# Two-layer trunk with attention, gated linear attention and convolution branches

A Trainium2 kernel in Tile, and a series of changes to it. Each change is traced through the code, then its result is given.

The kernel runs two layers whose projections stream weight units through a four-slot `raw` ring into hi/lo `F32R` pairs, and TensorE sums three partial products per block in PSUM. `pair_units` and `pair_steps` compute two column blocks with seven products: `prep_sums` and `prep_s1` rewrite the raw weights in place between the splits `prep_p`, `prep_a`, `prep_s1` and `prep_d`. In these splits ScalarE makes the hi half at once, and the subtract for the lo half is a deferred closure that `finish` calls. At build time `advance` places loads and preparations in code order among the steps, using `follows`, `wait` and the caps in `AHEAD`. Semaphores then follow the reads and writes in that code order, while rings such as `M`, `H` and `L` hand out slots.

## The inputs

The reference program's inputs, by name, type and shape:

~~~text
x: float32 [1, 512, 1024]
c: float32 [1, 1024]
ctx: float32 [1, 256, 1024]
c_ctx: float32 [1024]
w_ada: float32 [2, 1024, 3072]
b_ada: float32 [2, 3072]
g_pre: float32 [2, 1024]
g_post: float32 [2, 1024]
w_in: float32 [2, 1024, 12832]
conv_w: float32 [2, 3, 1024]
q_norm_g: float32 [2, 128]
k_norm_g: float32 [2, 128]
w_decay_fwd: float32 [2, 16, 512]
b_decay_fwd: float32 [2, 512]
w_decay_bwd: float32 [2, 16, 512]
b_decay_bwd: float32 [2, 512]
gla_norm_g: float32 [2, 256]
w_br_conv: float32 [2, 1024, 1024]
w_br_attn: float32 [2, 1024, 1024]
w_br_gla: float32 [2, 1024, 1024]
b_gate: float32 [2, 3072]
w_out: float32 [2, 1024, 1024]
~~~

## The kernel

This version passes the check below. Parts that the changes do not touch are left out, as marked.

~~~python
from contextlib import ExitStack
import numpy as np
import concourse.bass as bass
import concourse.tile as tile
from concourse import mybir
from concourse._compat import with_exitstack
F32 = mybir.dt.float32
F32R = mybir.dt.float32r
BF16 = mybir.dt.bfloat16
U8 = mybir.dt.uint8
AF = mybir.ActivationFunctionType
ALU = mybir.AluOpType
AX = mybir.AxisListType
P = 128
D = 1024
NK = D // P
NLAT, NCTX = 512, 256
NT = NLAT + NCTX
DEPTH = 2
HD = 128
DVH = 256
EPS = 1e-6
SCALE = HD ** -0.5
O_CB, O_CC, O_CX, O_CZ = 0, 1024, 2048, 3072
O_Q, O_K, O_V, O_ZA = 4096, 5120, 5376, 5632
O_GQ, O_GK, O_GV, O_RF, O_ZG, O_MG = 6656, 7168, 7680, 8704, 8736, 9760
V_PRE, V_ADA, V_GATE, V_CONV, V_DF, V_DB, V_GN, V_N = 0, 8, 24, 48, 72, 76, 80, 82
PARTS = ((0, 0), (0, 1), (1, 0))
RAW_BUFS, HL_BUFS = 4, 4
LOAD_NS = 3500.0
SETTLE_NS = 2500.0
REST_NS = 1000.0
AHEAD = {"raw": RAW_BUFS, "G": 5, "hl": HL_BUFS, "wo": 4, "s1": 1, "now": 99, "none": 99}
HN, NQ = NT // 2, 3
SLACK = {
# ... lines 36 to 44 left out
class Unit:
    def __init__(self, load, prep=None, ring="raw", out="hl", ns=1460.0):
        self.load, self.prep, self.ring, self.out, self.ns = load, prep, ring, out, ns
        self.raw = self.val = None
        self.until = self
        self.follows, self.wait = None, 0.0
        self.done, self.prepped, self.split, self.rest = -1e9, False, False, None
class Step:
    def __init__(self, fn, units=(), cost=1.0, lat=0.0, opens=()):
        self.fn, self.units, self.cost, self.lat, self.opens = fn, list(units), cost, lat, opens
def weave(main, side):
    total, want = sum(s.cost for s in main), sum(s.lat for s in side)
    scale = total / max(want, 1e-9)
    out, i, done, need = [], 0, 0.0, 0.0
    for s in side:
        need += s.lat * scale
        while i < len(main) and done + 1e-6 < need:
            done += main[i].cost
# ... lines 63 to 67 left out
def trunk(ctx, tc, T, out):
    nc = tc.nc
    pool = ctx.enter_context(tc.tile_pool(name="pool", bufs=1))
    psum = ctx.enter_context(tc.tile_pool(name="psum", bufs=1, space=bass.MemoryType.PSUM))
    dram = ctx.enter_context(tc.tile_pool(name="dram", bufs=1, space=bass.MemoryType.DRAM))
    ctx.enter_context(tc.manual_schedule())
    def H(dt=F32, name="h"):
        return pool.tile([P, NT], dt, tag="H", bufs=16, name=name)
    def G(dt=F32, name="g"):
        return pool.tile([P, NT], dt, tag="G", bufs=13, name=name)
    def M(dt=F32, name="m"):
        return pool.tile([P, NT], dt, tag="M", bufs=2, name=name)
    def L(dt=F32, name="l"):
        return pool.tile([P, 512], dt, tag="L", bufs=3, name=name)
    def small(shape, name, bufs=2, dt=F32):
        return pool.tile(list(shape), dt, tag=name, bufs=bufs, name=name)
    def psA():
        return psum.tile([P, 1024], F32, tag="A", bufs=2, name="psA")
    def psB():
        return psum.tile([P, 512], F32, tag="B", bufs=4, name="psB")
    mm, act, dve, pl = nc.tensor.matmul, nc.scalar, nc.vector, nc.gpsimd
    load = nc.sync.dma_start
    def tt(o, a, b, op, e=dve):
        e.tensor_tensor(out=o, in0=a, in1=b, op=op)
    def sub_parts(hi, lo, src):
        act.copy(out=hi, in_=src)
        tt(lo, src, hi.bitcast(F32), ALU.subtract)
    def halves(hi, lo, src):
        act.copy(out=hi, in_=src)
        return lambda: tt(lo, src, hi.bitcast(F32), ALU.subtract)
    ident = pool.tile([P, P], F32, name="ident")
    masks = pool.tile([P, 7, P], U8, name="masks")
    one = pool.tile([P, 1], F32, name="one")
    mhalf = pool.tile([P, 1], F32, name="mhalf")
    cst = pool.tile([P, NK, 32], F32, name="cst")
    mod = pool.tile([P, 512], F32, name="mod")
    def new_raw():
        return pool.tile([P, 1024], F32, tag="raw", bufs=RAW_BUFS, name="raw")
    def tr(o, i, n=P):
        nc.tensor.transpose(o, i, ident[:n, :n])
    def rstd_of(ms, n):
        r = small([P, 12], "rstd", bufs=3)[:, :n]
        tt(r, ms, mhalf.to_broadcast([P, n]), ALU.pow, pl)
        return r
    def mean_eps(ss, n, count):
        ms = small([P, 12], "ms", bufs=3)[:, :n]
        dve.tensor_scalar(out=ms, in0=ss, scalar1=1.0 / count, scalar2=EPS, op0=ALU.mult, op1=ALU.add)
        return ms
    def square_sum(x, ss):
        junk = small([P, 512], "junk", bufs=1, dt=BF16)
        act.activation(out=junk[:, :x.shape[-1]], in_=x, func=AF.Square, accum_out=ss)
    def exp_table():
        act.activation(out=small([P, 1], "tiny", bufs=1), in_=one, func=AF.Exp)
    def unit(w, cols, k0, nk, split=True):
        n = nk * sum(c[1] for c in cols)
# ... lines 123 to 130 left out
    def split_unit(u, n, nk):
        hl = pool.tile([P, 2, 1024], F32R, tag="hl", bufs=HL_BUFS, name="hl")
        u.val = [hl[:, s, :n].rearrange("p (k c) -> p k c", k=nk) for s in range(2)]
        return halves(hl[:, 0, :n], hl[:, 1, :n], u.raw[:, :n])
    def unit_a(w, c0):
        return unit(w, [(c0, P)], 0, NK)
    def units_b(w, cols):
        return [unit(w, cols, 0, 4), unit(w, cols, 4, 4)]
    def new_h():
        return pool.tile([P, 2 * NT], F32R, tag="hT", bufs=NK, name="hT")
# ... lines 141 to 151 left out
    def src_h(kb, c):
        if kb in hTa:
            return [hTa[kb][:, s, c] for s in range(2)]
        if c.start < NLAT:
            return [hTl[kb][:, s, c] for s in range(2)]
        return [hTc[kb][:, s, c.start - NLAT:c.stop - NLAT] for s in range(2)]
    def h_block(kb, tb, s):
        return hTl[kb][:, s, tb * P:(tb + 1) * P] if tb < 4 else hTc[kb][:, s, (tb - 4) * P:(tb - 3) * P]
    def gemm_a(ps, w, src, kbs=range(NK)):
        for kb in kbs:
            for i, (a, s) in enumerate(PARTS):
                for c, p in ps:
                    mm(p, lhsT=w[a][:, kb, :], rhs=src(kb, c)[s], start=(kb == 0 and i == 0), stop=(kb == NK - 1 and i == 2))
    def gemm_b(ps, u2, tb, second=False):
        for kb in range(NK):
            w = u2[kb // 4].val
            for i, (a, s) in enumerate(PARTS):
                mm(ps, lhsT=h_block(kb, tb, a), rhs=w[s][:, kb % 4, :], start=(kb == 0 and i == 0),
                   stop=(kb == NK - 1 and i == 2))
    def col_steps(u, src, ntok, evac, before=None, side=False):
# ... lines 172 to 175 left out
        def piece(i):
            if i == 0:
                if side:
                    A = psA()
# ... lines 180 to 188 left out
    TX = [{}, {}, {}, {}, {}]
    def pair_units(wa, ca, wb, cb):
        raws, val = [], {}
        def start(u, w, c0):
            u.raw = new_raw()
            load(out=u.raw.rearrange("p (k c) -> p k c", k=NK), in_=w[:, c0:c0 + P].rearrange("(k p) c -> p k c", p=P))
            raws.append(u.raw)
        def blocks(raw, k):
            return raw[:, :NQ * 256].rearrange("p (q two c) -> p q two c", q=NQ, two=2)[:, :, k, :]
        def split(name, n, raw):
            hl = pool.tile([P, 2, 1024], F32R, tag="hl", bufs=HL_BUFS, name="hl")
            val[name] = lambda kb: [hl[:, s, kb * P:(kb + 1) * P] for s in range(2)]
            return halves(hl[:, 0, :n], hl[:, 1, :n], raw[:, :n])
        def prep_p(u):
            return split("p", 1024, raws[0])
        def prep_sums(u):
            a, b = raws
            r = slice(NQ * 256, 1024)
            tt(blocks(b, 0), blocks(b, 0), blocks(b, 1), ALU.add, pl)
            tt(blocks(a, 0), blocks(b, 0), blocks(a, 0), ALU.subtract, pl)
            tt(blocks(a, 1), blocks(a, 1), blocks(a, 0), ALU.subtract, pl)
            if NQ < 4:
                tt(a[:, r], a[:, r], b[:, r], ALU.subtract, pl)
        def prep_a(u):
            return split("a", 1024, raws[0])
        def prep_s1(u):
            a, b = raws
            s1 = pool.tile([P, 2, NQ * P], F32R, tag="s1", bufs=1, name="s1")
            v = lambda i: s1[:, i, :].rearrange("p (q c) -> p q c", q=NQ)
            val["s1"] = lambda q: [s1[:, s, q * P:(q + 1) * P] for s in range(2)]
            low = halves(v(0), v(1), blocks(b, 0))
            def rest():
                low()
                tt(blocks(b, 0), blocks(b, 1), blocks(a, 0), ALU.subtract, pl)
            return rest
        def prep_d(u):
            return split("d", 1024, raws[1])
        up = Unit(lambda u: start(u, wa, ca), prep_p)
        us = Unit(lambda u: start(u, wb, cb), prep_sums, out="none")
        ua = Unit(lambda u: None, prep_a, ring="none", ns=0.0)
        u1 = Unit(lambda u: None, prep_s1, ring="none", out="s1", ns=0.0)
        ud = Unit(lambda u: None, prep_d, ring="none", ns=0.0)
        up.until, us.until = u1, ud
        us.follows, u1.follows = up, ua
        ua.follows, ua.wait = us, 6000.0
        ud.follows, ud.wait = u1, 4000.0
        return up, us, ua, u1, ud, val
    def pair_steps(wa, ca, wb, cb, evac):
        up, us, ua, u1, ud, val = pair_units(wa, ca, wb, cb)
        st = {}
        qs, rest = range(NQ), range(2 * NQ, NK)
        half = lambda kb, t: [hTa[kb][:, s, t * HN:(t + 1) * HN] for s in range(2)]
        even, odd = [2 * q for q in qs], [2 * q + 1 for q in qs]
        lo, up_ = slice(0, HN), slice(HN, NT)
        def product(name, ks, xs, more=None):
            ps = psB()[:, :HN]
            todo = [(val[name](k), x) for k, x in zip(ks, xs)]
            if more is not None:
                todo += [(val[more[0]](k), half(k, more[1])) for k in rest]
            for j, (w_, x) in enumerate(todo):
                for z, (a, b) in enumerate(PARTS):
                    mm(ps, lhsT=w_[a], rhs=x[b], start=(j == 0 and z == 0), stop=(j == len(todo) - 1 and z == 2))
            return ps
        x = lambda i: [TX[i][q] for q in qs]
        def p1():
            st["ab"], st["cd"], st["c"] = M(name="ab"), M(name="cd"), H(name="c")
            ps = product("p", even, [half(k, 0) for k in even])
            act.copy(out=st["ab"][:, lo], in_=ps)
        def p2():
            ps = product("p", odd, [half(k, 0) for k in odd], ("p", 0))
            tt(st["c"][:, lo], ps, st["ab"][:, lo], ALU.add)
        def p6():
            ps = product("a", even, x(2))
            tt(st["ab"][:, up_], ps, st["ab"][:, lo], ALU.add)
        def p3():
            ps = product("a", odd, [half(k, 1) for k in odd], ("a", 1))
            tt(st["c"][:, up_], ps, st["ab"][:, up_], ALU.add)
        def p7():
            ps = product("d", even, x(3))
            tt(st["cd"][:, lo], ps, st["ab"][:, up_], ALU.add)
        def p5():
            ps = product("s1", qs, x(1), ("d", 1))
            tt(st["cd"][:, up_], ps, st["cd"][:, lo], ALU.add)
            tt(st["c"][:, up_], ps, st["c"][:, up_], ALU.add)
        def p4():
            ps = product("d", odd, x(4), ("d", 0))
            tt(st["cd"][:, lo], ps, st["cd"][:, lo], ALU.add)
            evac(st["c"], st["cd"])
        a, b = 3 * NQ * 173.0, (12 + 3 * (4 - NQ)) * 173.0 if NQ < 4 else 12 * 173.0
        return [Step(p1, [up, us], a), Step(p2, [up], b), Step(p6, [ua, u1], a), Step(p3, [ua], b), Step(p7, [ud], a),
                Step(p5, [u1, ud], b), Step(p4, [ud], b)]
    def small_vectors(l, vec, start=None):
        def fn():
# ... lines 282 to 293 left out
        def fn2():
            ps = psB()
            tr(ps[:, :V_N], vec["rows"], V_N)
            v = pool.tile([P, V_N], F32, tag="vec", bufs=2, name="vec")
# ... lines 298 to 302 left out
    def ada_vectors(vec, a):
        vec["a"] = a
        vec["sh"] = pool.tile([P, 2, NK], F32, tag="sh", bufs=2, name="sh")
        vec["sc"] = pool.tile([P, 2, NK], F32, tag="sc", bufs=2, name="sc")
    def ada_unit(l, cols, kb):
        def go(u):
            raw = new_raw()
            u.raw = [raw[:, :512], raw[:, 512:]]
            for j, c in enumerate(cols):
                load(out=u.raw[j], in_=T["w_ada"][l, kb * P:(kb + 1) * P, c:c + 512])
        return Unit(go)
    def ada_rows(l, cols, r0s):
        us = [ada_unit(l, cols, kb) for kb in range(NK)]
        n = len(r0s)
        def piece(i):
            ps = psB()
            for g, r0 in enumerate(r0s):
                for j in range(2):
                    rj = r0 + 32 * j
                    mm(ps[rj:rj + 32, :], lhsT=cst[:, n * i + g, :], rhs=us[n * i + g].raw[j], start=True, stop=True,
                       tile_position=(0, rj))
            rows = slice(r0s[0], r0s[-1] + 64)
            if i == 0:
                dve.tensor_copy(out=mod[rows, :], in_=ps[rows, :])
            else:
                tt(mod[rows, :], ps[rows, :], mod[rows, :], ALU.add)
        return [Step(lambda i=i: piece(i), us[n * i:n * i + n], 600.0, 2.0 * n) for i in range(NK // n)]
    def to_columns(vec, k0, nk, r0s, c0, rows):
        pt = psB()
# ... lines 332 to 345 left out
    def ada_half(l, hf, vec):
        steps = ada_rows(l, (hf * 512, D + hf * 512), (0, 64))
        return steps + [Step(lambda: to_columns(vec, 4 * hf, 4, (0, 64), 0, P), lat=3)]
    def ada_quarter(q, vec):
        r0, c0 = 64 * (q // 2), 256 * (q % 2)
        us, st = [], {}
        for k0, nk in ((0, 3), (3, 3), (6, 2)):
            def go(u, k0=k0, nk=nk):
                u.raw = [G(name="wada")[:, :nk * 256].rearrange("p (k c) -> p k c", k=nk) for _ in range(2)]
                for j in range(2):
                    load(out=u.raw[j], in_=T["w_ada"][0, k0 * P:(k0 + nk) * P, j * D + q * 256:j * D + (q + 1) * 256].rearrange(
                        "(k p) c -> p k c", p=P))
            us.append(Unit(go, None, "G", ns=730.0 * nk))
        def piece(i):
            if i == 0:
                st["ps"] = psB()
            for k in range(3 if i < 2 else 2):
                kb = 3 * i + k
                for j in range(2):
                    rj = r0 + 32 * j
                    mm(st["ps"][rj:rj + 32, :256], lhsT=cst[:, kb, :], rhs=us[i].raw[j][:, k, :],
                       start=(kb == 0), stop=(kb == NK - 1), tile_position=(0, rj))
            if i == 2:
                dve.tensor_copy(out=mod[r0:r0 + 64, c0:c0 + 256], in_=st["ps"][r0:r0 + 64, :256])
        return ([Step(lambda i=i: piece(i), [us[i]], 800.0) for i in range(3)],
                Step(lambda: to_columns(vec, 2 * q, 2, (r0,), c0, 64 if q < 2 else P)))
    def gate_rows(l):
        def fn():
            for src, op in ((T["b_ada"][l][2 * D:], ALU.add), (T["g_post"][l], ALU.mult)):
                t = L(name="gp")[64:128, :512]
                pl.memset(t, 0.0)
                for j in range(2):
                    load(out=t[32 * j:32 * j + 2, :], in_=src[j * 512:(j + 1) * 512].partition_broadcast(2))
# ... lines 379 to 386 left out
    def x_rows(l, tb, j):
        c = slice(j * 512, (j + 1) * 512)
        if tb >= 4:
            return T["ctx"][0, (tb - 4) * P:(tb - 3) * P, c]
        return (T["x"][0] if l == 0 else x1_dram)[tb * P:(tb + 1) * P, c]
    def sum_halves(ss):
        ms = mean_eps(ss[:, 0:1], 1, D)
        dve.scalar_tensor_tensor(out=ms, in0=ss[:, 1:2], scalar=1.0 / D, in1=ms, op0=ALU.mult, op1=ALU.add)
        return rstd_of(ms, 1)
    def make_h(kb, xns, t, vec, st):
# ... lines 397 to 411 left out
        else:
            act.activation(out=hf, in_=ps[:, :n], func=AF.Identity, bias=sh, scale=sc)
        act.copy(out=ht[:, 0, :], in_=hf)
        st[t, kb] = (hf, ht)
    def make_h_low(kb, t, st):
        hf, ht = st[t, kb]
        tt(ht[:, 1, :], hf, ht[:, 0, :].bitcast(F32), ALU.subtract,
           dve if t == 0 and (kb % 2 == 0 or "dve" in st) else pl)
    def attention(l, nq, u_dram, z_d=None, z_done=()):
        w = T["w_in"][l]
        S = []
        tab = {}
        slack = lambda name: SLACK[name][l]
        def tables(key):
# ... lines 426 to 430 left out
            load(out=Sn, in_=T["sin"].rearrange("(b p) d -> p b d", p=P))
            tt(C, C, g.unsqueeze(1).to_broadcast([P, 4, P]), ALU.mult, pl)
            gv = g.rearrange("p (a h d) -> p a h d", a=2, h=2)
            for b in range(4):
# ... lines 435 to 438 left out
        def rope_heads(st, key, nt, heads, first):
            C, Sn, g = tab[key]
            ms = mean_eps(st["ss"][:, :nt * heads], nt * heads, HD)
            st["r"] = rstd_of(ms, nt * heads)
# ... lines 443 to 462 left out
        def squares(st, ps, tbs, heads):
# ... lines 464 to 466 left out
            for h0 in range(0, n, 2):
                qv = sq[:, :2 * heads * P].rearrange("p (b c) -> p b c", b=2)
                act.activation(out=qv, in_=pv[:, h0:h0 + 2, :], func=AF.Square)
                dve.tensor_reduce(out=st["ss"][:, (tbs[0] + h0) * heads:(tbs[0] + h0 + 2) * heads],
                                  in_=sq[:, :2 * heads * P].rearrange("p (x d) -> p x d", d=P), axis=AX.X, op=ALU.add)
        def burst(us, st, tbs, heads, big):
            ps = psA() if big else psB()
            if "ps" not in st:
# ... lines 475 to 479 left out
        def burst_out(st, n, heads, extra=None):
            ps, tbs = st["ps"][n]
            if extra:
                extra(ps, tbs)
            squares(st, ps, tbs, heads)
        def transposed(xh, nt, hi, lo):
            ps = psA()
            for tb in range(nt):
                tr(ps[:, tb * P:(tb + 1) * P], xh[:, tb * P:(tb + 1) * P])
            sub_parts(hi[:, :nt * P], lo[:, :nt * P], ps[:, :nt * P])
        for g in range(2):
# ... lines 491 to 506 left out
            def k_tr(kv=kv, K=K):
                K["k"] = (G(F32R, name="kThi"), G(F32R, name="kTlo"))
                transposed(kv["xh"][0], 6, *K["k"])
            k_step = Step(k_tr, cost=650, lat=slack("k_tr"))
            for hp in range(2):
                h0 = g * 4 + hp * 2
                uq = units_b(w, [(O_Q + h0 * HD, 2 * HD)])
                Q = {}
# ... lines 515 to 525 left out
                def q_tr(j, Q=Q, nt=nt):
                    Q[j] = (G(F32R, name="qThi"), G(F32R, name="qTlo"))
                    transposed(Q["xh"][j], nt, *Q[j])
# ... lines 529 to 566 left out
                def normal(n):
                    k0 = 0 if n["tp"] < 2 else NLAT
                    for pe, sm, rs in n["pe"]:
                        dve.reciprocal(out=rs, in_=sm)
                        act.activation(out=pe[:, k0:], in_=pe[:, k0:], func=AF.Copy, scale=rs)
                def values(n, K=K, h0=h0):
# ... lines 573 to 580 left out
                    U = n["U"][:, :256]
# ... lines 582 to 594 left out
                        def sn(n=ns[i], f=scores, g_=normal):
                            f(n)
                            g_(n)
# ... lines 598 to 600 left out
    def gla(l, nq, u_dram, vec, sz, z_d=None, z_done=()):
# ... lines 602 to 604 left out
        S = []
        R = {}
# ... lines 607 to 613 left out
        def evac_r(ps, st):
            R["r"] = G(F32R, name="rT")
            ps = ps[0][1]
            act.copy(out=R["r"][:96, :], in_=ps[:96, :])
            tt(R["r"][32:64, :], ps[32:64, :], R["r"][32:64, :].bitcast(F32), ALU.subtract)
        def side_cols(u, ntok, evac, lat):
            steps = col_steps(u, src_h, ntok, evac, side=True)
            for i, s in enumerate(steps):
                s.lat = lat if i == 0 else 0.0
            return steps
# ... lines 624 to 626 left out
        heads = []
        def decay_weights(h, Hd):
            raw = L(name="wdr")[:96, :256].rearrange("p (d c) -> p d c", d=2)
            pl.memset(raw, 0.0)
            for d, name in enumerate(("w_decay_fwd", "w_decay_bwd")):
                for i in range(3):
                    r0 = 32 * i + 16 * d
                    load(out=raw[r0:r0 + 16, d, :], in_=T[name][l][:, h * P:(h + 1) * P])
            Hd["wraw"] = raw
# ... lines 636 to 641 left out
        def decays(h, Hd):
            Hd["dec"] = []
            for d in range(2):
# ... lines 645 to 648 left out
                e, a = G(name="e"), G(name="a")
                act.activation(out=e, in_=ps[:, :NT], func=AF.Abs, bias=b)
                dve.tensor_scalar(out=a, in0=ps[:, :NT], scalar1=b, scalar2=0.0, op0=ALU.add, op1=ALU.min)
                Hd["dec"].append((a, e))
            for a, e in Hd["dec"]:
                act.activation(out=e, in_=e, func=AF.Exp, scale=-1.0)
            for a, e in Hd["dec"]:
                act.activation(out=e, in_=e, func=AF.Ln, bias=one)
            for n in ("Sf", "Pb"):
                Hd[n] = G(name=n)
                pl.memset(Hd[n], 1.0)
        def decays2(Hd):
            for a, e in Hd["dec"]:
                tt(a, a, e, ALU.subtract)
            for a, e in Hd["dec"]:
                act.activation(out=a, in_=a, func=AF.Exp, scale=1.0 / 16.0)
            Hd["Pf"], Hd["Sb"] = (x[0] for x in Hd["dec"])
        for h in range(4):
            Hd = Hds[h]
            def evac_q(ps, st, Hd=Hd):
                Hd["q"] = G(name="q")
                act.activation(out=Hd["q"][:, :nq], in_=ps[0][1], func=AF.Copy, scale=SCALE)
            def evac_k(ps, st, Hd=Hd):
                Hd["k"] = G(name="k")
                act.copy(out=Hd["k"], in_=ps[0][1])
            def v_burst(us, tbs, big, Hd=Hd):
                if "v" not in Hd:
                    Hd["v"] = [G(name="v") for _ in range(2)]
                ps = psA() if big else psB()
                for i, tb in enumerate(tbs):
                    gemm_b(ps[:, i * 256:(i + 1) * 256], us, tb)
                at = 0
                while at < len(tbs):
# ... lines 682 to 685 left out
            def v_of(c, Hd=Hd):
                return Hd["v"][c // 3][:, (c % 3) * 256:(c % 3 + 1) * 256]
            def hv(t, n, m):
                return t[:, :n].rearrange("p (n two m) -> p n two m", two=2, m=m)
# ... lines 690 to 708 left out
            def merge_exclusive(lev, Hd=Hd):
                m = 1 << lev
                bs = [P, NT // (2 * m), m]
                pf, sf, sb, pb = (hv(Hd[n], NT, m) for n in ("Pf", "Sf", "Sb", "Pb"))
                tt(sf[:, :, 0, :], sf[:, :, 0, :], pf[:, :, 1, m - 1:m].to_broadcast(bs), ALU.mult, pl)
                tt(pb[:, :, 1, :], pb[:, :, 1, :], sb[:, :, 0, 0:1].to_broadcast(bs), ALU.mult, pl)
            def merge(lev, Hd=Hd):
                m = 1 << lev
# ... lines 717 to 720 left out
            def diagonal(Hd=Hd, build=build, merge_exclusive=merge_exclusive):
# ... lines 722 to 724 left out
                merge_exclusive(0)
                act.activation(out=Hd["att"][:, :nq], in_=ps[:, :nq], func=AF.Copy, scale=2.0)
            def level(lev, Hd=Hd, build=build, merge=merge, merge_exclusive=merge_exclusive):
                ps = score_mm(Hd["K"], Hd["Q"])
# ... lines 729 to 736 left out
            def finals(Hd=Hd):
# ... lines 738 to 740 left out
                for d, n, o in ((0, "Pf", P - 1), (1, "Sb", 0)):
                    pl.tensor_copy(out=Hd["tot"][:, d, :], in_=Hd[n].rearrange("p (c t) -> p c t", t=P)[:, :, o])
            def q_finals(Hd=Hd):
                for n in ("Pf", "Sb"):
                    tt(Hd[n][:, :nq], Hd[n][:, :nq], Hd["q"][:, :nq], ALU.mult)
# ... lines 746 to 801 left out
            def out_tr(cp, Hd=Hd, h=h):
# ... lines 803 to 819 left out
                else:
                    for j in range(2):
                        act.activation(out=o[:, j * 256:(j + 1) * 256], in_=pt[:, j * 256:(j + 1) * 256], func=AF.Copy,
                                       scale=vec["v"][:, V_GN + j:V_GN + j + 1])
                if h == 3:
                    return
                later.append(lambda: load(
                    out=u_dram[2 * h * P:(2 * h + 2) * P, cp * 256:(cp + 1) * 256].rearrange("(j p) t -> p j t", p=P),
                    in_=o.rearrange("p (j t) -> p j t", j=2)))
            S.append(Step(lambda Hd=Hd: decay_parts(Hd), lat=slack("g_parts")))
            S += side_cols(unit_a(w, O_GQ + h * HD), nq, evac_q, slack("g_q"))
            S.append(Step(lambda h=h, Hd=Hd: decays(h, Hd), cost=700, lat=slack("g_decays")))
            S += side_cols(unit_a(w, O_GK + h * HD), NT, evac_k, slack("g_k"))
            S.append(Step(lambda Hd=Hd: decays2(Hd), lat=slack("g_decays2")))
            uv = units_b(w, [(O_GV + h * DVH, DVH)])
            S.append(Step(diagonal, cost=1000, lat=slack("g_diag")))
            for lev in range(7):
                S.append(Step(lambda lev=lev, f=level: f(lev), cost=1000, lat=slack("g_lev0" if lev == 0 else "g_lev")))
                if lev == 6:
                    S.append(Step(lambda uv=uv, f=v_burst: f(uv, [4, 5], False), uv, 5200, slack("g_v")))
                if lev == 6:
                    S.append(Step(lambda uv=uv, f=v_burst: f(uv, [0, 1, 2, 3], True), uv, 10400, slack("g_v2")))
            if h == 3:
                S[-1].last_h = True
            S.append(Step(finals, lat=slack("g_fin")))
            S.append(Step(key_tr, cost=1300, lat=slack("g_ktr")))
            S.append(Step(q_finals, lat=slack("g_qfin")))
            S.append(Step(lambda f=states: f(0, 2), cost=1730, lat=slack("g_st0")))
            S.append(Step(lambda f=states: f(2, 4), cost=1730, lat=slack("g_st1")))
            S.append(Step(lambda f=states: f(4, 5), cost=870, lat=slack("g_st2")))
            ncp = nqb // 2
            for i in range(ncp + 2):
                if i >= 2:
                    S.append(Step(lambda cp=i - 2, f=out_tr: f(cp), cost=450, lat=slack("g_outtr")))
                if 1 <= i <= ncp:
                    S.append(Step(lambda cp=i - 1, f=scaled: f(cp), lat=slack("g_scaled")))
                if i == ncp and h < 3:
                    S.append(Step(lambda h=h: decay_weights(h + 1, Hds[h + 1]), lat=0))
                if i < ncp:
                    S.append(Step(lambda cp=i, f=outs: f(cp), cost=2600, lat=slack("g_outs")))
            heads.append(S)
            S = []
        return heads
    def conv_y(l, nq, vec, sink, kbs=range(NK)):
        w = T["w_in"][l]
        segs = [(0, NLAT)] + ([(NLAT, NT)] if nq > NLAT else [])
        S = []
        for kb in kbs:
            c = {}
            def tap(t, kb=kb):
                return vec["v"][:, V_CONV + t * 8 + kb:V_CONV + t * 8 + kb + 1]
            def evac_c(ps, st, c=c):
                c["u"] = H(name="u")
                for x, p in ps:
                    act.copy(out=c["u"][:, x], in_=p)
            def evac_x(ps, st, c=c, tap=tap):
                u = c["u"]
                for x, p in ps:
                    tt(u[:, x], p, u[:, x], ALU.mult)
                c["u0"] = u
            def taps(i, c=c, tap=tap):
                u = c["u0"]
                if i == 0:
                    c["cv"] = H(name="cv")
                    pl.tensor_scalar(out=c["cv"][:, :nq], in0=u[:, :nq], scalar1=tap(1), scalar2=None, op0=ALU.mult)
                cv = c["cv"]
                for a, b in segs[i - 2:i - 1] if i >= 2 else ():
                    for o, x, w_ in ((cv[:, a + 1:b], u[:, a:b - 1], tap(0)), (cv[:, a:b - 1], u[:, a + 1:b], tap(2))):
                        dve.scalar_tensor_tensor(out=o, in0=x, scalar=w_, in1=o, op0=ALU.mult, op1=ALU.add)
            def evac_z(ps, st, c=c):
                sz = c["u"] = M(name="sz")
                for x, p in ps:
                    act.activation(out=sz[:, x], in_=p, func=AF.Silu)
                exp_table()
            def evac_b(ps, st, c=c, kb=kb):
                cv = c["cv"]
                for x, p in ps:
                    tt(cv[:, x], cv[:, x], p, ALU.mult)
                y = c["u"]
                tt(y[:, :nq], cv[:, :nq], y[:, :nq], ALU.mult)
                sink(kb, y)
            for o, f in ((O_CC, evac_c), (O_CX, evac_x), (O_CZ, evac_z), (O_CB, evac_b)):
                steps = col_steps(unit_a(w, o + kb * P), src_h, nq, f, side=nq > NLAT and o in (O_CC, O_CX))
                if o == O_CZ and kb > 0:
                    for i, s_ in enumerate(steps):
                        s_.fn = (lambda g=s_.fn, i=i, t_=taps: (g(), t_(i)))
                elif o == O_CZ:
                    steps[3].fn = (lambda g=steps[3].fn, t_=taps: (g(), [t_(i) for i in range(4)]))
                S += steps
        return S
    def first_projections(vec, y_d, sg_d, z_d, z_done, zg_done):
        w = T["w_in"][0]
        store = lambda dst, src: later.append(lambda: load(out=dst, in_=src))
        rows = lambda kb: slice(kb * P, (kb + 1) * P)
        def conv_pairs(kb):
            c = {}
            def tap(t):
                return vec["v"][:, V_CONV + t * 8 + kb:V_CONV + t * 8 + kb + 1]
            def evac_cx(u, d):
                tt(u, d, u, ALU.mult, pl)
                c["u"] = u
            def taps(i):
                u = c["u"]
                if i == 0:
                    c["cv"] = H(name="cv")
                    pl.tensor_scalar(out=c["cv"], in0=u, scalar1=tap(1), scalar2=None, op0=ALU.mult)
                cv = c["cv"]
                for a, b in ((0, NLAT), (NLAT, NT))[i - 2:i - 1] if i >= 2 else ():
                    for o, x, w_ in ((cv[:, a + 1:b], u[:, a:b - 1], tap(0)), (cv[:, a:b - 1], u[:, a + 1:b], tap(2))):
                        dve.scalar_tensor_tensor(out=o, in0=x, scalar=w_, in1=o, op0=ALU.mult, op1=ALU.add)
            def evac_zb(z, d):
                cv = c["cv"]
                act.activation(out=z, in_=z, func=AF.Silu)
                exp_table()
                tt(cv, d, cv, ALU.mult, pl)
                tt(cv, cv, z, ALU.mult, pl)
                store(y_d[rows(kb), :], cv)
            zb = pair_steps(w, O_CZ + kb * P, w, O_CB + kb * P, evac_zb)
            for i in range(4):
                zb[i].fn = (lambda g=zb[i].fn, i=i: (g(), taps(i)))
            return pair_steps(w, O_CC + kb * P, w, O_CX + kb * P, evac_cx) + zb
        def act_pairs(off, dst, func, bias_at=None, done=None):
            S = []
            for kb in range(0, NK, 2):
                def evac(c, d, kb=kb):
                    e = H(name="e2")
                    bias = (lambda k: {}) if bias_at is None else (
                        lambda k: {"bias": vec["v"][:, bias_at + k:bias_at + k + 1]})
                    act.activation(out=e, in_=d, func=func, **bias(kb + 1))
                    act.activation(out=c, in_=c, func=func, **bias(kb))
                    exp_table()
                    store(dst[rows(kb), :], c)
                    store(dst[rows(kb + 1), :], e)
                    if done is not None:
                        done.extend((kb, kb + 1))
                S += pair_steps(w, off + kb * P, w, off + (kb + 1) * P, evac)
            return S
        conv = sum((conv_pairs(kb) for kb in range(1, NK)), [])
        gates = [act_pairs(O_MG + b * D, sg_d[b], AF.Sigmoid, V_GATE + 8 * b) for b in range(3)]
        return conv, gates, [act_pairs(O_ZA, z_d[0], AF.Silu, done=z_done), act_pairs(O_ZG, z_d[1], AF.Silu, done=zg_done)]
    def load_y(src, Y):
        def start(u, kb):
            u.raw = new_raw()[:, :NT]
            load(out=u.raw, in_=src[kb * P:(kb + 1) * P, :])
        return [Unit(lambda u, kb=kb: start(u, kb), lambda u: Y.append(split_to(u.raw, NT)), out="now", ns=1100.0) for kb in range(NK)]
    def behind(before, us, products, cost):
        g = [Step(lambda: None, [u], cost) for u in us]
        p = products
        S = before[:-4] + [g[0], before[-4], g[1], before[-3], g[2], before[-2], g[3], before[-1]]
        S += [p[0], p[4], g[4], g[5], p[1], p[5], g[6], g[7], p[2], p[6], p[3], p[7]]
        return S + p[8:]
    def split_to(src, n, where=None):
        where = where or H
        hi, lo = where(F32R, name="hi"), where(F32R, name="lo")
        sub_parts(hi[:, :n], lo[:, :n], src)
        return hi, lo
    def gated_y(l, nq, off, u_dram, Y):
        S = []
        for kb in range(NK):
            def before(st, kb=kb):
                st["u"] = M(name="u")
                load(out=st["u"][:, :nq], in_=u_dram[kb * P:(kb + 1) * P, :nq])
            def evac(ps, st):
                sz = M(name="sz")
                act.activation(out=sz[:, :nq], in_=ps[0][1], func=AF.Silu)
                tt(sz[:, :nq], sz[:, :nq], st["u"][:, :nq], ALU.mult)
                Y.append(split_to(sz[:, :nq], nq))
            S += col_steps(unit_a(T["w_in"][l], off + kb * P), src_h, nq, evac, before)
        return S
    def branch(l, nq, br, wname, Y, vec, mg_dram, sg_d=None):
        def src_y(kb, c):
            return [t[:, c] for t in Y[kb]]
        S = []
        for nb in range(NK):
# ... lines 994 to 996 left out
            def evac_g(ps, st, c=c, nb=nb):
                c["sg"] = M(name="sg")
                act.activation(out=c["sg"][:, :nq], in_=ps[0][1], func=AF.Sigmoid,
                               bias=vec["v"][:, V_GATE + br * 8 + nb:V_GATE + br * 8 + nb + 1])
                if br == 0:
# ... lines 1002 to 1020 left out
    def branch_c(l, nq, u_dram, vec, mg_dram, merged, sz, sg_d=None, z_d=None):
# ... lines 1022 to 1024 left out
        for kb in range(NK):
            def evac_z(ps, st, kb=kb):
                sz[kb] = H(name="sz")
                act.activation(out=sz[kb][:, :nq], in_=ps[0][1], func=AF.Silu)
            early += col_steps(unit_a(w, O_ZG + kb * P), src_h, nq, evac_z)
        for nb in range(NK):
            def evac_g(ps, st, nb=nb):
                sg[nb] = H(name="sg")
                act.activation(out=sg[nb][:, :nq], in_=ps[0][1], func=AF.Sigmoid,
                               bias=vec["v"][:, V_GATE + 16 + nb:V_GATE + 17 + nb])
            early += col_steps(unit_a(w, O_MG + 2 * D + nb * P), src_h, nq, evac_g)
        def fetch(kb):
            u[kb] = (M if z_d is None else G)(name="u")
            load(out=u[kb][:, :nq], in_=u_dram[kb * P:(kb + 1) * P, :nq])
            if z_d is not None:
                sz[kb] = u[kb]
        def gate(kb):
            tt(sz[kb][:, :nq], sz[kb][:, :nq], u[kb][:, :nq], ALU.mult)
        def parts(kb):
            v = new_h().rearrange("p (s n) -> p s n", s=2)
            Y[kb] = v[:, 0, :], v[:, 1, :]
            sub_parts(v[:, 0, :nq], v[:, 1, :nq], sz[kb][:, :nq])
        def src_y(kb, c):
            return [t[:, c] for t in Y[kb]]
        gating = [[Step(lambda f=f, kb=kb: f(kb)) for f in (fetch, gate, parts)] for kb in range(NK)]
        for nb in range(NK):
            def before(st, nb=nb):
                st["m"] = (M if z_d is None else G)(name="m")
                pl.dma_start(out=st["m"][:, :nq], in_=mg_dram[1][nb * P:(nb + 1) * P, :nq])
                if sg_d is not None:
                    sg[nb] = G(name="sg")
# ... lines 1056 to 1064 left out
    def w_out(l, order, merged, xn, h_ctx):
        w = T["w_out"][l]
        S = []
        o0, gb, fl = {}, {}, {}
        ps0 = {}
        u0 = [unit(w, [(0, 512)], 2 * i, 2) for i in range(4)]
        u1 = [unit(w, [(512, 512)], 2 * i, 2) for i in range(4)]
        def prep_wo(u):
            rv = u.raw.rearrange("p (k c) -> p k c", k=2)
            u.val = []
            for k in range(2):
                b = h_base[2 * u1.index(u) + k] = new_h()
                t = b[:, :1024].rearrange("p (s n) -> p s n", s=2)
                sub_parts(t[:, 0, :], t[:, 1, :], rv[:, k, :])
                u.val.append(t)
        for u in u1:
            u.prep, u.out = prep_wo, "wo"
        def first(i):
            if i == 0:
                for tb in order:
                    if len(ps0) < 4 and len(ps0) % 2 == 0:
                        A = psA()
# ... lines 1087 to 1106 left out
        def second(n, tb, kbs):
# ... lines 1108 to 1114 left out
            for kb in kbs:
                for z, (a, b) in enumerate(PARTS):
                    mm(ps, lhsT=merged[kb][a][:, tb * P:(tb + 1) * P], rhs=u1[kb // 2].val[kb % 2][:, b, :],
                       start=(kb == 0 and z == 0), stop=(kb == NK - 1 and z == 2))
        def stats(tb):
# ... lines 1120 to 1138 left out
        def normed(tb):
            f = fl[tb]
            xn[tb] = [G(name="xn")[:, :512] for _ in range(2)]
            for j in range(2):
                dve.tensor_scalar(out=xn[tb][j], in0=f["y"][j], scalar1=f["r2"], scalar2=None, op0=ALU.mult)
# ... lines 1144 to 1161 left out
    x1_dram = dram.tile([NLAT, D], F32, name="x1")
    vecs = [{} for _ in range(DEPTH)]
    xn = {}
    def setup():
# ... lines 1166 to 1179 left out
        a = pool.tile([P, V_N], F32, tag="vec", bufs=2, name="avec")[:, :24]
# ... lines 1181 to 1183 left out
    def load_x0(tb):
        x0[tb] = [H(name="x0")[:, :512] for _ in range(2)]
        for j in range(2):
            load(out=x0[tb][j], in_=x_rows(0, tb, j))
    def norm_x0(tb):
        ss = small([P, 2], "ssx", bufs=6)
        for j in range(2):
            square_sum(x0[tb][j], ss[:, j:j + 1])
        x0[tb].append(sum_halves(ss))
    def scale_x0(tb):
        for j in range(2):
            dve.tensor_scalar(out=x0[tb][j], in0=x0[tb][j], scalar1=x0[tb][2], scalar2=None, op0=ALU.mult)
        xn[tb] = x0[tb][:2]
    def set_masks(l0, l1):
        n = (l1 - l0) * P
        raw = M(name="mraw")[:, :n]
        pl.dma_start(out=raw, in_=T["masks"][:, l0:l1, :].rearrange("p l t -> p (l t)"))
        pl.tensor_copy(out=masks[:, l0:l1, :].rearrange("p l t -> p (l t)"), in_=raw)
# ... lines 1202 to 1241 left out
        def low():
            for kb in (2 * q, 2 * q + 1):
                tt(hTa[kb][:, 1, :], f[kb], hTa[kb][:, 0, :].bitcast(F32), ALU.subtract)
# ... lines 1245 to 1251 left out
    def zipped(*lists):
        return [s for group in zip(*lists) for s in group]
    def lagged(steps):
        a, b = steps[::2], steps[1::2]
        return a[:1] + [x for p in zip(a[1:], b) for x in p] + b[-1:]
# ... lines 1257 to 1263 left out
    def norm_steps(tbs):
        S = []
# ... lines 1266 to 1276 left out
    for l in range(DEPTH):
        nq = NT if l == 0 else NLAT
        vec = vecs[l]
        u_att = dram.tile([D, NT], F32, name=f"u_att{l}")
        u_gla = dram.tile([D, NT], F32, name=f"u_gla{l}")
        mg_dram = [dram.tile([D, NT], F32, name=f"mg{l}_{b}") for b in range(2)]
# ... lines 1283 to 1285 left out
        y_d = [dram.tile([D, NT], F32, name=f"sp{i}") for i in range(6)] if l == 0 else None
# ... lines 1287 to 1291 left out
        C, X, Z = conv[:4], conv[4:8], conv[8:12]
# ... lines 1293 to 1368 left out
    def finish(u):
        if u.rest:
            u.rest()
        u.rest, u.split, u.done = None, True, clock
    def prepare(u):
        u.rest, u.prepped, u.done = u.prep(u), True, clock
        if not u.rest:
            finish(u)
    def advance(i, needed):
# ... lines 1378 to 1385 left out
        while moved:
# ... lines 1387 to 1394 left out
            if n_prep < len(line) and line[n_prep] in units[:n_load]:
                u = line[n_prep]
                due = n_prep <= must or (clock >= u.arrival and (not u.follows or (u.follows.split and clock >= u.follows.done + u.wait)))
                if due and live(i if n_prep <= must else settled, u.out) < AHEAD[u.out]:
                    if u.follows and not u.follows.split:
# ... lines 1400 to 1422 left out
_INS = ["x", "c", "ctx", "c_ctx", "w_ada", "b_ada", "g_pre", "g_post", "w_in", "conv_w", "q_norm_g", "k_norm_g",
# ... lines 1424 to 1444 left out
def kernel(**inputs):
# ... lines 1446 to 1451 left out
    for name, a in feeds.items():
        arrays[f"in_{name}"] = a
        T[name] = nc.dram_tensor(f"in_{name}", a.shape, mybir.dt.from_np(a.dtype), kind="ExternalInput").ap()
    out = nc.dram_tensor("out", (1, NLAT, D), F32, kind="ExternalOutput").ap()
# ... lines 1456 to 1460 left out
~~~

## The check

Each version is built for the chip and then run in the instruction-level simulator with its race detector on. The run must end, and the outputs must be finite and agree with the reference within bounds. A version can fail by a data race (a PSUM bank conflict among them), a semaphore race, a deadlock, NaN or inf, wrong values, a read of memory that it has not written, or a refusal by the build. The simulator fills memory that was never written with NaN and refuses most reads of bytes that still belong to an earlier tile. Tile gives a tile its slot at its first write; tiles of one tag take their slots in the order in which the code first writes them, while other ready work may be reordered; a deadlock over slots is found when the kernel is built.

## Change 1, to the kernel above

~~~diff
--- before.py
+++ after.py
@@ -229,7 +229,6 @@
         u1 = Unit(lambda u: None, prep_s1, ring="none", out="s1", ns=0.0)
         ud = Unit(lambda u: None, prep_d, ring="none", ns=0.0)
         up.until, us.until = u1, ud
-        us.follows, u1.follows = up, ua
         ua.follows, ua.wait = us, 6000.0
         ud.follows, ud.wait = u1, 4000.0
         return up, us, ua, u1, ud, val
@@ -844,6 +843,8 @@
             S.append(Step(finals, lat=slack("g_fin")))
             S.append(Step(key_tr, cost=1300, lat=slack("g_ktr")))
             S.append(Step(q_finals, lat=slack("g_qfin")))
+            if h < 3:
+                S.append(Step(lambda h=h: decay_weights(h + 1, Hds[h + 1]), lat=0))
             S.append(Step(lambda f=states: f(0, 2), cost=1730, lat=slack("g_st0")))
             S.append(Step(lambda f=states: f(2, 4), cost=1730, lat=slack("g_st1")))
             S.append(Step(lambda f=states: f(4, 5), cost=870, lat=slack("g_st2")))
~~~

The change removes the `follows` links from `us` to `up` and from `u1` to `ua`, and adds a second `decay_weights(h + 1, ...)` step after `q_finals` while keeping the later one. Two things are to be checked: whether `prep_sums` overwrites `raws[0]` only after both halves of `prep_p` have read it, and whether the `L` ring's three slots can hold both `raw` tiles without a deadlock.

`prep_p` returns `halves(...)`: its `act.copy` reads `raws[0]` at once, while `tt(lo, src, hi.bitcast(F32), ALU.subtract)` stays in `u.rest` until `finish` runs it and sets `split`. `prep_sums` writes `blocks(a, 0)`, `blocks(a, 1)` and, as `NQ` is 3, `a[:, r]`: 384 + 384 + 256, all 1024 columns of `raws[0]`. With `us.follows` None, `due` tests only `n_prep <= must` and `clock >= u.arrival`, and `if u.follows and not u.follows.split:` is false. `p1` lists `[up, us]`, so the GpSimd writes can enter the code while `up.rest` is pending. Losing `u1.follows` is harmless: `u1` writes `s1` and `raws[1]`, and `prep_a` reads `raws[0]`.

The first added `raw` is touched by one memset and six loads. The second call rebinds `Hd["wraw"]` to a tile with the same contents, so the first slot frees without any later step.

The deferred subtract, ordered after the writes, takes old `hi` from new `raws[0]`. There is no race, but `p1` and `p2` multiply by wrong weights, and the outputs are wrong.

Verdict: it gives wrong values.

Result: the version gave wrong values.

~~~text
output 0 (1, 512, 1024): relative error 1.152e+00 (under 2e-2 is asked for); farthest at (0, 6, 886): 14.119657516479492 for -27.908937454223633
~~~

## Change 2, to the kernel above

~~~diff
--- before.py
+++ after.py
@@ -916,13 +916,13 @@
             def tap(t):
                 return vec["v"][:, V_CONV + t * 8 + kb:V_CONV + t * 8 + kb + 1]
             def evac_cx(u, d):
-                tt(u, d, u, ALU.mult, pl)
+                tt(u, d, u, ALU.mult)
                 c["u"] = u
             def taps(i):
                 u = c["u"]
                 if i == 0:
                     c["cv"] = H(name="cv")
-                    pl.tensor_scalar(out=c["cv"], in0=u, scalar1=tap(1), scalar2=None, op0=ALU.mult)
+                    act.activation(out=c["cv"], in_=u, func=AF.Copy, scale=tap(1))
                 cv = c["cv"]
                 for a, b in ((0, NLAT), (NLAT, NT))[i - 2:i - 1] if i >= 2 else ():
                     for o, x, w_ in ((cv[:, a + 1:b], u[:, a:b - 1], tap(0)), (cv[:, a:b - 1], u[:, a + 1:b], tap(2))):
@@ -931,8 +931,8 @@
                 cv = c["cv"]
                 act.activation(out=z, in_=z, func=AF.Silu)
                 exp_table()
-                tt(cv, d, cv, ALU.mult, pl)
-                tt(cv, cv, z, ALU.mult, pl)
+                tt(cv, d, cv, ALU.mult)
+                tt(cv, cv, z, ALU.mult)
                 store(y_d[rows(kb), :], cv)
             zb = pair_steps(w, O_CZ + kb * P, w, O_CB + kb * P, evac_zb)
             for i in range(4):
~~~

The change moves three multiplies in `evac_cx` and `evac_zb` from GpSimd to VectorE, and the first tap of `conv_pairs` from GpSimd to a ScalarE `AF.Copy` activation. Two things are to be checked: whether `AF.Copy` with `scale=tap(1)` gives the same per-channel product in `c["cv"]`, and whether the new engine orders let every `M` and `H` slot be released without a cyclic wait.

An ACTIVATE computes `func(scale * in + bias)`, and `tap(1)` is a `[P, 1]` column, one value per partition. `AF.Copy` without a bias therefore writes `u` times the channel's tap, the product that `pl.tensor_scalar` formed. Input and output are the full `[P, NT]` F32 tiles, so all 768 columns of `cv` are written before `taps(2)` and `taps(3)` update them. The Trainium skill's ScalarE page puts copy in every table set, so no other table is needed.

In the `M` ring, `ab` is last read by the add in `p7` and `cd` by the multiply in `evac`, called at the end of `p4`. The next pair writes its `ab` in `p1` and its `cd` in `p7`, both later in the code than those reads. In the `H` ring, `cv` is first written in `taps(0)`, after the `evac_cx` multiply that it reads; `u` is last read in `taps(3)`, `z` in the last multiply and `cv` by its store, and the change moves none of these reads and writes in the code. ScalarE waits for VectorE at `taps(0)` and VectorE for ScalarE at `taps(2)` and after the Silu. Each wait points to earlier code, so no circle forms.

Verdict: it passes the check.

Result: the version passed the check.

## Change 3, to the kernel above

~~~diff
--- before.py
+++ after.py
@@ -219,7 +219,7 @@
             low = halves(v(0), v(1), blocks(b, 0))
             def rest():
                 low()
-                tt(blocks(b, 0), blocks(b, 1), blocks(a, 0), ALU.subtract, pl)
+                tt(blocks(b, 0), blocks(b, 1), blocks(a, 0), ALU.subtract)
             return rest
         def prep_d(u):
             return split("d", 1024, raws[1])
@@ -230,8 +230,8 @@
         ud = Unit(lambda u: None, prep_d, ring="none", ns=0.0)
         up.until, us.until = u1, ud
         us.follows, u1.follows = up, ua
-        ua.follows, ua.wait = us, 6000.0
-        ud.follows, ud.wait = u1, 4000.0
+        ua.follows, ua.wait = us, 2500.0
+        ud.follows, ud.wait = u1, 1500.0
         return up, us, ua, u1, ud, val
     def pair_steps(wa, ca, wb, cb, evac):
         up, us, ua, u1, ud, val = pair_units(wa, ca, wb, cb)
~~~

The change moves the last subtract of `prep_s1` from GpSimd to VectorE and shortens `ua.wait` to 2500.0 and `ud.wait` to 1500.0. Two things are to be checked: whether `prep_a` and `prep_d` still come after the writes of `prep_sums` and `rest` to `raws` under the shorter waits, and whether `low()` has read `blocks(b, 0)` before the subtract overwrites it.

`prep_sums` returns None, so `prepare(us)` calls `finish(us)` in the same call: `us.split` becomes True only once its four writes stand in the code. `prep_s1` returns `rest`, so `u1.split` becomes True only after `rest` has issued its subtract. The timed arm of `due` still demands `u.follows.split`; 2500.0 and 1500.0 enter only as `clock >= u.follows.done + u.wait`, a delay added on top. The arm `n_prep <= must` reads no `wait`, and `if u.follows and not u.follows.split:` still tests for an unfinished `u1`. Preparing sooner cannot overfill the rings, since `live(...) < AHEAD[u.out]` caps `hl` at its 4 slots.

`rest` calls `low()` first, and `low` is a `tt` on the default engine, VectorE, that reads `blocks(b, 0)`. The overwriting `tt` follows on the same queue, which the Trainium skill's PSUM page calls strict FIFO, and the tracked write-after-read covers both `low()` and ScalarE's earlier `act.copy`. Its inputs `blocks(b, 1)` and `blocks(a, 0)` lie apart from its output, in SBUF from partition 0, so `ud` receives the same difference.

Verdict: it passes the check.

Result: the version passed the check.
